# A change to a kernel

A Trainium2 kernel in raw Bass. Each change is traced through the code before it is run; then its result is given, and at the end why.

## The inputs

From the reference program:

~~~python
D_MODEL = 1024
BATCH = 1
SEQ = 2048
DEPTH = 2
BLOCK = 128
MLA_HEADS = 6
MLA_Q_RANK = 192
MLA_KV_RANK = 128
MLA_NOPE = 64
MLA_ROPE = 32
MLA_V = 64
DIFF_HEADS = 4
DIFF_QK = 32
DIFF_V = 64
SWA_HEADS = 6
SWA_KV_HEADS = 2
SWA_DIM = 64
WINDOW = 128
W_MLA = MLA_HEADS * MLA_V
W_DIFF = DIFF_HEADS * DIFF_V
W_SWA = SWA_HEADS * SWA_DIM
D_MIX = W_MLA + W_DIFF + W_SWA
IN_SIZES = (MLA_Q_RANK, MLA_KV_RANK, MLA_ROPE,
            DIFF_HEADS * 2 * DIFF_QK, DIFF_HEADS * 2 * DIFF_QK, W_DIFF,
            W_SWA, SWA_KV_HEADS * SWA_DIM, SWA_KV_HEADS * SWA_DIM,
            D_MIX)
D_IN = sum(IN_SIZES)
REL_BUCKETS = 32
REL_MAX_DIST = 128
BIAS_HEADS = DIFF_HEADS + SWA_HEADS
ROPE_THETA = 10000.0
DEEPNORM_ALPHA = (2 * DEPTH) ** 0.25
DEEPNORM_BETA = (8 * DEPTH) ** -0.25
kernel_name = "hymba_style_mla_diff_swa_encoder"
_drawn_inputs = setup_inputs
def setup_inputs(seed: int = 0) -> dict:
    key = jax.random.key(seed)
    ks = jax.random.split(key, 14)
    f32 = jnp.float32
    nrm = lambda k, shape, sc: jax.random.normal(k, shape, f32) * sc
    return {
        "x": nrm(ks[0], (BATCH, SEQ, D_MODEL), 1.0),
        "w_in": nrm(ks[1], (DEPTH, D_MODEL, D_IN), D_MODEL ** -0.5),
        "mla_q_norm": 1.0 + nrm(ks[2], (DEPTH, MLA_Q_RANK), 0.02),
        "mla_kv_norm": 1.0 + nrm(ks[3], (DEPTH, MLA_KV_RANK), 0.02),
        "mla_w_uq": nrm(ks[4], (DEPTH, MLA_Q_RANK, MLA_HEADS * (MLA_NOPE + MLA_ROPE)), MLA_Q_RANK ** -0.5),
        "mla_w_ukv": nrm(ks[5], (DEPTH, MLA_KV_RANK, MLA_HEADS * (MLA_NOPE + MLA_V)), MLA_KV_RANK ** -0.5),
        "diff_lambda": nrm(ks[6], (DEPTH, 4, DIFF_QK), 0.1),
        "diff_subln": 1.0 + nrm(ks[7], (DEPTH, DIFF_V), 0.02),
        "swa_sink": nrm(ks[8], (DEPTH, SWA_HEADS), 0.5),
        "rel_bias": nrm(ks[9], (REL_BUCKETS, BIAS_HEADS), 0.3),
        "w_out": nrm(ks[10], (DEPTH, D_MIX, D_MODEL), DEEPNORM_BETA * D_MIX ** -0.5),
        "ln_g": 1.0 + nrm(ks[11], (DEPTH, D_MODEL), 0.02),
        "ln_b": nrm(ks[12], (DEPTH, D_MODEL), 0.02),
    }
def setup_inputs(seed=0):
    import zlib
    import numpy as np
    out = dict(_drawn_inputs(seed))
    spreads = {}
    factors = {'mla_q_norm': 8.0,
     'mla_kv_norm': 8.0,
     'mla_w_uq': 3.834,
     'mla_w_ukv': 3.647,
     'diff_lambda': 8.0,
     'diff_subln': 8.0,
     'swa_sink': 64.0,
     'rel_bias': 4.791}
    for name, (base, spread) in spreads.items():
        noise = np.random.default_rng([zlib.crc32(name.encode()), seed]).standard_normal(out[name].shape)
        drawn = base * np.exp(spread * noise) if base else spread * noise
        out[name] = __import__('jax').numpy.asarray(drawn.astype(out[name].dtype))
    for name, factor in factors.items():
        out[name] = (out[name] * factor).astype(out[name].dtype)
    return out
~~~

## The kernel

This version passes the check below. Parts that the changes do not touch are left out, as marked.

~~~python
import math
from contextlib import ExitStack
import numpy as np
import concourse.bass as bass
from concourse import mybir
ALU = mybir.AluOpType
ACT = mybir.ActivationFunctionType
F32 = mybir.dt.float32
F32R = mybir.dt.float32r
AX = mybir.AxisListType
ds = bass.ds
DEPTH = 2
SEQ = 2048
# ... lines 14 to 32 left out
N_RAW, N_SPLIT = 8, 8
N_TILES = N_RAW + N_SPLIT
# ... lines 35 to 88 left out
def input_projection(shared, layer, c_ident, x, w_in, w_lat, w_val, q_norm, kv_norm, w_uq, w_uk, w_uv, c_rope, c_rope_tok,
# ... lines 90 to 93 left out
    HALF, HB = SEQ // 2, NB // 2
# ... lines 95 to 98 left out
    WSLOTS, SLOTS = 2, 3
# ... lines 100 to 118 left out
    for hf in range(2):
        latent_jobs(2 * hf, 0)
        latent_jobs(2 * hf, 1)
        for t in range(N_TILES):
            g = hf * N_TILES + t
# ... lines 124 to 128 left out
            if t < 2:
                latent_jobs(2 * hf + 1, t)
# ... lines 131 to 134 left out
    def split_count(g):
        return g // N_TILES * N_SPLIT + max(g % N_TILES + 1 - N_RAW, 0)
    with ctx:
# ... lines 138 to 144 left out
        w_raw = sb("w_raw", [P, WSLOTS, KD, P])
        w_hi = sb("w_hi", [P, WSLOTS, KD, P], F32R)
        w_lo = sb("w_lo", [P, WSLOTS, KD, P], F32R)
# ... lines 148 to 180 left out
        w_loaded = [sem(f"w_loaded{n}") for n in range(WSLOTS)]
# ... lines 182 to 211 left out
        def chunk_of_step(b):
            return b // 4 - 1 if b % 4 == 0 and b % HB else None
        with nc.Block() as block:
            @block.sync
            def _(sp):
                def load_x(b):
                    if b:
                        sp.wait_ge(x_turned, b)
                    sp.dma_start(x_rows[:, :], x[b * P:(b + 1) * P, :]).then_inc(x_loaded, 16)
# ... lines 221 to 223 left out
                    sp.dma_start(rope[:, :, :], c_rope[:, :, c * CH:(c + 1) * CH].rearrange("a p n -> p a n")
                                 ).then_inc(rope_loaded, 16)
                def load_w(g):
                    if g >= WSLOTS:
                        sp.wait_ge(w_lo_ready, g - WSLOTS + 1)
                    else:
                        sp.wait_ge(u_lo, 2)
                    sp.dma_start(w_raw[:, g % WSLOTS].rearrange("p k m -> p (k m)"), w_in[layer, g % N_TILES]
                                 ).then_inc(w_loaded[g % WSLOTS], 16)
                def load_group(n):
                    hi, lo, src, part, piece = GROUPS[n]
                    sp.dma_start(pieces[piece], src[layer, :, PIECE * part:PIECE * (part + 1)]
                                 ).then_inc(piece_loaded[piece], 16)
                def store_latent(c, part):
                    at = slice(c * CH, (c + 1) * CH)
                    if part == 0:
                        sp.wait_ge(c_lo_ready, 4 * (c + 1))
                        sp.dma_start(kr_d[:, :, at].rearrange("a r n -> r a n"),
                                     c_turned[RANK_B:RANK_B + ROPE, :, 1, :].bitcast(F32)).then_inc(kr_stored, 16)
                    for kind, t in JOB_PARTS[part]:
                        if (kind, t) in (JOBS[0], JOBS[-1]):
                            u = 2 * part
                            sp.wait_ge(mla_val_copied, 4 * c + u + 2)
                            sp.dma_start(v_d[0:MLA_HEADS, :, 4 * c + u:4 * c + u + 2, :].rearrange(
                                "h p b d -> p h (b d)"), mla_val[:, :, :, :].rearrange("p h b d -> p h (b d)")
                                ).then_inc(mla_val_stored, 16)
                        s = slot_of["lat", c, kind, t]
                        if kind == "turn":
                            sp.wait_ge(rot_lo, 2 * c + t + 1)
                            heads, width, dst = range(4 * t, 4 + 2 * t), ROPE, lambda h: mq_d[h, :, NOPE:, at]
                        else:
                            sp.wait_ge(lat_lo, len(LOWS) * c + low_at[kind, t] + 1)
                            heads, width = range(2 * t, 2 * t + 2), NOPE
                            dst = (lambda h: mq_d[h, :, 0:NOPE, at]) if kind == "query" else (lambda h: mk_d[h, :, :, at])
                        for i, h in enumerate(heads):
                            sp.dma_start(dst(h).rearrange("a r n -> r a n"),
                                         out[i * width:(i + 1) * width, s, :].rearrange("p (a n) -> p a n", a=2)
                                         ).then_inc(out_stored[s], 16)
                def store_values(b):
                    sp.wait_ge(val_copied, b + 1)
                    sp.dma_start(v_d[MLA_HEADS:V_HEADS, :, b - 1:b + 1, :].rearrange("h p b d -> p h (b d)"),
                                 val[:, :, :, :].rearrange("p h b d -> p h (b d)")).then_inc(val_stored, 16)
                def store_tile(g):
                    t = g % N_TILES
                    at = slice(g // N_TILES * HALF, (g // N_TILES + 1) * HALF)
                    sp.wait_ge(tile_out, g + 1)
                    if t < N_RAW:
                        s = slot_of["gate", g]
                        sp.dma_start(raw_d[t, :, at], out[:, s, :]).then_inc(out_stored[s], 16)
                        return
                    rows = slice((t - N_RAW) * P, (t - N_RAW + 1) * P)
                    s = slot_of["high", g]
                    sp.dma_start(split_d[0, rows, at], out[:, s, :]).then_inc(out_stored[s], 16)
                    sp.wait_ge(tile_lo, split_count(g))
                    s = slot_of["low", g]
                    sp.dma_start(split_d[1, rows, at], out[:, s, :]).then_inc(out_stored[s], 16)
                load_x(0)
                if layer == 0:
                    sp.dma_start(ident[:, :], c_ident).then_inc(ident_loaded, 16)
                for n in range(3):
                    load_group(n)
                for n in range(2):
                    sp.dma_start(rope_tok[:, n], c_rope_tok[n]).then_inc(tok_loaded, 16)
                load_x(1)
                sp.wait_ge(group_lo, 1)
                load_group(3)
                for dst, src in ((gains[:, 0:1], q_norm[layer, 0:P, :]), (gains[0:RANK_B, 1:2], q_norm[layer, P:Q_RANK, :]),
                                 (gains[:, 2:3], kv_norm[layer])):
                    sp.dma_start(dst, src).then_inc(u_loaded, 16)
                load_rope(0)
                load_x(2)
                sp.wait_ge(group_lo, 3)
                for hi, lo, raw, gain, src in UPS:
                    sp.dma_start(raw, src).then_inc(u_loaded, 16)
                for hf in range(2):
                    for b in range(hf * HB, (hf + 1) * HB):
                        if b % 2 == 0 and b % HB:
                            store_values(b - 1)
                        if 3 <= b + 2 <= HB or HB + 2 <= b + 2 < NB and hf == 1:
                            load_x(b + 2)
# ... lines 304 to 309 stand in the diff
                            store_latent(c, 1)
                            load_rope(c + 1)
                    store_values((hf + 1) * HB - 1)
                    for t in range(N_TILES):
                        g = hf * N_TILES + t
                        if 1 <= t <= 2:
                            store_latent(2 * hf + 1, t - 1)
                            if g == 2:
# ... lines 318 to 326 stand in the diff
                for s in range(SLOTS):
                    sp.wait_ge(out_stored[s], totals_[s])
            @block.gpsimd
            def _(pool):
                def split_w(g):
                    s = g % WSLOTS
                    pool.wait_ge(w_loaded[s], 16 * (g // WSLOTS + 1))
                    if g >= WSLOTS:
                        pool.wait_ge(tile_psum, 2 * (g - WSLOTS) + 2)
                    nc.gpsimd.tensor_copy(w_hi[:, s], w_raw[:, s]).then_inc(w_hi_ready, 1)
                    pool.wait_ge(w_hi_ready, g + 1)
                    nc.gpsimd.tensor_tensor(w_lo[:, s], w_raw[:, s], w_hi[:, s], ALU.subtract).then_inc(w_lo_ready, 1)
                def turn(c, n):
                    rows = slice(0, P) if n == 0 else slice(0, 2 * ROPE)
                    pool.wait_ge(rot_cut, 4 * c + 2 * n + 2)
                    nc.gpsimd.tensor_tensor(rot_a[rows, :], rot_a[rows, :], rot_b[rows, :], ALU.add).then_inc(rot_sum, 1)
                    pool.wait_ge(rot_sum, 2 * c + n + 1)
                    pool.wait_ge(lat_hi, len(JOBS) * c + job_at["turn", n] + 1)
                    s = slot_of["lat", c, "turn", n]
                    nc.gpsimd.tensor_tensor(out[rows, s, CH:HALF].bitcast(F32R), rot_a[rows, :], out[rows, s, 0:CH],
                                            ALU.subtract).then_inc(rot_lo, 1)
                nc.gpsimd.memset(half_neg[:, :], -0.5).then_inc(neg_set, 1)
                pool.wait_ge(neg_set, 1)
                if layer == 0:
                    nc.gpsimd.memset(ones[:, :], 1.0).then_inc(ones_set, 1)
                    pool.wait_ge(ones_set, 1)
                for hf in range(2):
                    for b in range(hf * HB, (hf + 1) * HB):
                        pool.wait_ge(mean_ready, b + 1)
                        nc.gpsimd.tensor_tensor(inv[:, b, :], mean_sq[:, b, :], half_neg[:, :], ALU.pow
                                                ).then_inc(inv_ready, 1)
                        c = chunk_of_step(b)
                        if c is not None:
                            turn(c, 0)
                            turn(c, 1)
# ... lines 362 to 369 stand in the diff
                def turn_x(b):
                    pe.wait_ge(x_loaded, 16 * (b + 1))
                    if b:
                        pe.wait_ge(x_lo_ready, b)
                    if b == HB:
                        pe.wait_ge(tile_lo, split_count(N_TILES - 4))
                    for k in range(KD):
                        last = nc.tensor.transpose(psum[:, XT + k // 4, k % 4 * P:(k % 4 + 1) * P],
                                                   x_rows[:, k * P:(k + 1) * P], ident[:, :])
                    last.then_inc(x_turned, 1)
                def tokens(bank, at, hi, lo):
                    for k in range(KD):
                        for n, (xt, w) in enumerate(((x_hi, hi), (x_hi, lo), (x_lo, hi))):
                            last = nc.tensor.matmul(psum[:, bank, 0:GROUP], xt[:, k, at], w[:, k, :],
                                                    start=(k == 0 and n == 0), stop=(k == KD - 1 and n == 2))
                    return last
                def latent(c, part):
                    pe.wait_ge(c_lo_ready, 4 * (c + 1))
                    for n in USE_PARTS[part]:
                        kind, at = USES[n]
                        u = c * NU + n
                        if u >= 3:
                            freed, count = use_freed(u - 3)
                            pe.wait_ge(freed, count)
                        if kind == "value":
                            for i, (p, w) in enumerate(((0, ukv_hi), (1, ukv_hi), (0, ukv_lo))):
                                last = nc.tensor.matmul(use_bank(u)[:, 0:KW], c_turned[:, p, 2, at * P:(at + 1) * P],
                                                        w[:, 1, :], start=(i == 0), stop=(i == 2))
                        else:
                            if kind == "key":
                                col, blocks, w_h, w_l = at * P, ((0, 2, P),), ukv_hi, ukv_lo
                            else:
                                col = at * P if kind == "query" else at
                                blocks, w_h, w_l = ((0, 0, P), (1, 1, RANK_B)), uq_hi, uq_lo
                            terms = [(w, p, b) for b in blocks for w, p in ((w_h, 0), (w_h, 1), (w_l, 0))]
                            for i, (w, p, (wb, cb, rows)) in enumerate(terms):
                                last = nc.tensor.matmul(use_bank(u), w[0:rows, wb, col:col + P], c_turned[0:rows, p, cb, :],
                                                        start=(i == 0), stop=(i == len(terms) - 1))
                        last.then_inc(use_psum, 1)
                def tile(g):
                    t, s = g % N_TILES, g % WSLOTS
                    pe.wait_ge(w_lo_ready, g + 1)
                    if t >= 4:
                        if t - 4 < N_RAW:
                            pe.wait_ge(tile_out, g - 3)
                        else:
                            pe.wait_ge(tile_lo, split_count(g - 4))
                    elif t >= 2:
                        for u in range(3):
                            freed, count = use_freed((2 * (g // N_TILES) + 2) * NU - 3 + u)
                            pe.wait_ge(freed, count)
                    for ch in range(2):
                        for k in range(KD):
                            for n, (w, xt) in enumerate(((w_hi, x_hi), (w_hi, x_lo), (w_lo, x_hi))):
                                last = nc.tensor.matmul(psum[:, 2 * (g % 4) + ch, :], w[:, s, k, :],
                                                        xt[:, k, ch * CH:(ch + 1) * CH],
                                                        start=(k == 0 and n == 0), stop=(k == KD - 1 and n == 2))
                        last.then_inc(tile_psum, 1)
                if layer == 0:
                    pe.wait_ge(ident_loaded, 16)
                turn_x(0)
                for hf in range(2):
                    for b in range(hf * HB, (hf + 1) * HB):
                        at = slice(b % HB * P, (b % HB + 1) * P)
                        pe.wait_ge(x_lo_ready, b + 1)
                        if b == 0:
                            pe.wait_ge(group_lo, 2)
                        else:
                            pe.wait_ge(scaled, b)
                        if b == HB:
                            pe.wait_ge(tile_lo, split_count(N_TILES - 3))
                        tokens(LAT, at, wl_hi, wl_lo).then_inc(l_psum, 1)
                        if (b + 1) % HB:
                            turn_x(b + 1)
                        c = chunk_of_step(b)
                        if c is not None:
                            if c == 0:
                                pe.wait_ge(u_lo, NUP)
                            if c == 2:
                                pe.wait_ge(tile_lo, split_count(N_TILES - 1))
# ... lines 450 to 460 left out
                        if b == HB:
                            pe.wait_ge(tile_lo, split_count(N_TILES - 2))
# ... lines 463 to 466 left out
                    for t in range(N_TILES):
                        g = hf * N_TILES + t
                        if hf == 0 and t == N_TILES - 1:
                            turn_x(HB)
                        if 1 <= t <= 2:
                            latent(2 * hf + 1, t - 1)
                        if t == 1:
                            pe.wait_ge(val_copied, (hf + 1) * HB)
                        tile(g)
            @block.scalar
            def _(act):
                def x_high(b):
                    at = slice(b % HB * P, (b % HB + 1) * P)
                    act.wait_ge(x_turned, b + 1)
                    if b >= HB:
                        act.wait_ge(tile_psum, 2 * N_TILES - 1 + (b % HB >= 4))
# ... lines 483 to 527 left out
                for hf in range(2):
                    for b in range(hf * HB, (hf + 1) * HB):
# ... lines 530 to 541 left out
                        if (b + 1) % HB:
# ... lines 543 to 563 left out
                    for t in range(N_TILES):
                        g = hf * N_TILES + t
                        if 1 <= t <= 2:
                            latent(2 * hf + 1, t - 1)
                        if g == N_TILES - 1:
                            x_high(HB)
# ... lines 570 to 578 left out
            def _(dve):
                def x_low(b):
                    at = slice(b % HB * P, (b % HB + 1) * P)
# ... lines 582 to 621 left out
                for hf in range(2):
                    for b in range(hf * HB, (hf + 1) * HB):
# ... lines 624 to 647 left out
                        if (b + 1) % HB:
# ... lines 649 to 660 left out
                    for t in range(N_TILES):
                        g = hf * N_TILES + t
                        if t == 1:
                            latent(2 * hf + 1)
                        if t < N_RAW:
                            continue
                        if g == N_TILES - 1:
                            x_low(HB)
# ... lines 669 to 676 left out
def latent_attention(shared, layer, tables, mq_d, mk_d, kr_d, v_d, o_d):
# ... lines 678 to 680 left out
    HALF = SEQ // 2
# ... lines 682 to 687 left out
    with ctx:
# ... lines 689 to 738 left out
        with nc.Block() as block:
# ... lines 740 to 810 left out
            def _(pe):
                def sweep(g):
# ... lines 813 to 819 left out
                    elif g >= 6:
# ... lines 821 to 1038 left out
def diff_attention(shared, layer, lam_vecs, split_d, v_d, band_d, side_d, block_d, o_d, totals):
# ... lines 1040 to 1043 left out
    HALF = SEQ // 2
    SLOTS, TURN, PV = 3, 6, 7
# ... lines 1046 to 1518 left out
def output_projection(shared, layer, x, raw_d, o_d, totals, subln, w_out, ln_g, ln_b, c_pairs, dst):
# ... lines 1520 to 1528 left out
    with ctx:
# ... lines 1530 to 1562 left out
        with nc.Block() as block:
            @block.sync
            def _(sp):
# ... lines 1566 to 1570 left out
                def load_w(k):
                    sp.dma_start(w_raw[:, k % RAW, :], w_out[layer, k * P:(k + 1) * P, :]).then_inc(w_loaded[k % RAW], 16)
                def load_x(n):
                    sp.dma_start(x_in[:, n % 2, :], x[n * P:(n + 1) * P, :]).then_inc(x_loaded[n % 2], 16)
# ... lines 1575 to 1582 left out
                for k in range(RAW):
                    load_w(k)
                load_chunk(1)
                for k in range(RAW, KD):
                    sp.wait_ge(w_lo_ready, k - RAW + 1)
                    load_w(k)
                for n in range(2):
                    load_x(n)
                for c in range(NCO):
# ... lines 1592 to 1594 left out
                    for n in range(TB * c, TB * (c + 1)):
                        if n >= 1:
                            store(n - 1)
                        if 1 <= n and n + 1 < NB:
                            sp.wait_ge(summed, n)
                            load_x(n + 1)
# ... lines 1601 to 1824 left out
def kernel(**inputs):
# ... lines 1826 to 1829 left out
    w_in = a["w_in"][:, :, columns].reshape(DEPTH, KD, P, N_TILES, P)
# ... lines 1831 to 1836 left out
    arrays = {
        "x": a["x"].reshape(SEQ, D),
        "w_in": w_in.transpose(0, 3, 2, 1, 4).reshape(DEPTH, N_TILES, P, KD * P),
# ... lines 1840 to 1863 left out
~~~

## The check

Each version is built for the chip and then run in the instruction-level simulator with its race detector on. The run must end, and the outputs must be finite and agree with the reference within bounds. A version can fail by a data race, a semaphore race, a deadlock, NaN or inf, wrong values, a read of memory that it has not written, or a refusal by the build. The simulator fills memory that was never written with NaN and refuses most reads of bytes that still belong to an earlier tile.

## Change 1, to the kernel above

~~~diff
--- before.py
+++ after.py
@@ -304,6 +304,8 @@
                         if b == 3:
                             for g in range(WSLOTS):
                                 load_w(g)
+                        if b % HB == HB - 1:
+                            load_w(hf * N_TILES + WSLOTS)
                         c = chunk_of_step(b)
                         if c is not None:
                             store_latent(c, 0)
@@ -318,9 +320,9 @@
                                 load_rope(2)
                         if g == N_TILES - 1:
                             load_x(HB + 1)
+                        elif g + WSLOTS + 1 < 2 * N_TILES:
+                            load_w(g + WSLOTS + 1)
                         store_tile(g)
-                        if g + WSLOTS < 2 * N_TILES:
-                            load_w(g + WSLOTS)
                 sp.wait_ge(kr_stored, 16 * NCH)
                 sp.wait_ge(val_stored, 16 * HB)
                 sp.wait_ge(mla_val_stored, 32 * NCH)
@@ -362,8 +364,9 @@
                         elif b % HB in (5, 6):
                             split_w(hf * N_TILES + b % HB - 5)
                     turn(2 * hf + 1, 0)
+                    split_w(hf * N_TILES + WSLOTS)
                     turn(2 * hf + 1, 1)
-                    for t in range(WSLOTS, N_TILES):
+                    for t in range(WSLOTS + 1, N_TILES):
                         split_w(hf * N_TILES + t)
             @block.tensor
             def _(pe):
~~~

### Trace

1. The diff, hunk by hunk.
 - Sync, token steps: at `b % HB == HB - 1` it adds `load_w(hf * N_TILES + WSLOTS)`. This touches `w_raw` slot 0, `w_loaded[0]`, and a wait on `w_lo_ready`.
 - Sync, tile loop: `load_w(g + WSLOTS)` after `store_tile(g)` becomes `load_w(g + WSLOTS + 1)` before it, as an `elif` of `g == N_TILES - 1`.
 - Pool: `split_w(hf * N_TILES + WSLOTS)` moves between `turn(2 * hf + 1, 0)` and `turn(2 * hf + 1, 1)`. The later loop starts at `WSLOTS + 1`.

2. Is each tile loaded once, in order? Here HB=8, N_TILES=16, WSLOTS=2. At b=3 tiles 0 and 1 load; at b=7 tile 2. In the tile loop g=0 gives 3, g=1 gives 4, and g=14 gives 17. At g=15 the `if` takes `load_x(9)` and no load. At b=15 tile 18 loads; g=16 gives 19, g=28 gives 31, and g=29 would give 32, which is refused. The sequence 0..31 has no gap or repeat, and `w_in[layer, g % N_TILES]` stays within 0..15.

3. Does the pool split the same set in order? For hf=0: 0 and 1 at b=5 and 6, then 2, then 3..15. For hf=1: 16 and 17 at b=13 and 14, then 18, then 19..31. `pool.wait_ge(w_hi_ready, g + 1)` therefore still matches the count.

4. Can an early load overwrite `w_raw` while it is read? `sp.wait_ge(w_lo_ready, g - WSLOTS + 1)` for tile 2 asks for 1, which is the end of `split_w(0)`. That split's copy is finished too, by the `w_hi_ready` wait before the subtract. Tile 18 asks for 17, the end of `split_w(16)`. Tile 31 asks for 30, the end of `split_w(29)`. Each slot's last readers are done before its DMA issues.

5. Can two DMAs fill one semaphore? Tile 2 adds to `w_loaded[0]` only after `split_w(0)` passed its wait for 16, so 32 can come only from both. At tile 18 the pool wants 160, and nine earlier even tiles gave 144, all consumed. The Trainium skill's DMA page warns that two in-flight DMAs sharing a semaphore can satisfy a wait early; here each slot has only one in flight.

6. Are `w_hi` and `w_lo` still protected from the tensor engine? `split_w(2)` waits for `tile_psum` 2, both halves of tile 0. `split_w(18)` waits for 34, both halves of tile 16. The moved split carries its own wait.

7. Does the moved split close a cycle with `turn(1, 1)`? PE order is tile 0, latent(1,0), tile 1, latent(1,1), tile 2. `split_w(2)` needs tile 0, which needs only `w_lo_ready` 1, and the load issued at b=7. It needs nothing from `turn(1, 1)`. Tile 1 needs `w_lo_ready` 2, reached at b=6. `turn(1, 1)` therefore follows, then `split_w(3)` with `tile_psum` 4. For hf=1, tile 16 needs `w_lo_ready` 17, reached at b=13, so `split_w(18)` proceeds likewise.

8. Can the sync queue block at b=7 or b=15? At b=7 it waits on the split of pool step 5. The x load for block 8 was issued at b=6, and `load_x(9)` is not issued until g=15. Pool step 5 needs `mean_ready` 6 and the turns of chunk 0, whose stores sync issued at b=4. At b=15 the last x load went out at b=13, and chunk 2's stores at b=12, so `split_w(16)` can finish; tile 16's load went out at g=13.

9. Can a load placed before `store_tile(g)` starve the output slots? `load_w(g + 3)` needs `split_w(g + 1)`, hence tile g-1 on PE. For t >= 4 that tile waits only for outputs of tile g-5, whose slot needs stores already issued. At g=1, `load_w(4)` needs `split_w(2)`, behind `turn(1, 0)`; `store_latent(1, 0)` comes earlier in that trip. At g=2, `load_w(5)` needs `split_w(3)`, behind `turn(1, 1)`; `store_latent(1, 1)` is also earlier. At g=0 the count 2 already stands. The slot table's order tile 0, latent(1,0), tile 1, latent(1,1) is the store order still. JOB_PARTS is left out, but both parts precede the waits that depend on them.

10. Across halves: `load_w(17)` at g=14 asks for 16, meaning `split_w(15)`, which needs tile 13 and a load issued at g=12. At g=15 `load_x(9)` waits for `x_turned` 9 from `turn_x(8)`, issued before tile 15; that is free of the stores of tile 15.

11. No operand, shape or space changes. The riskiest access is the b=15 DMA into slot 0, closed by `w_lo_ready` 17; the riskiest ordering is `load_w(4)` before `store_tile(1)`, closed by the moved split, which stands behind `turn(1, 0)` but ahead of `turn(1, 1)`. The forecast is a pass.

Verdict before the run: it passes the check (chance of passing: 94 in 100).

### Result

The version passed the check. It also gave the right result on a Trainium2 chip.

## Why change 1 passed

A near version deadlocked:

~~~text
DeadlockException: Deadlock detected!
simulate(): machine quiescent with 41 timeline(s) still parked — deadlock:
  core 0 I-139: parked on SemWait { wait: SyncWait { sync_type: semaphore, id: 117, ant_name: Some("in0_w_lo_ready"), wait_mode: sem_ge_imm, wait_value: Some(3), wait_reg: None }, receive_overhead_ns: 0 }
  core 0 I-1404: parked on SemWait { wait: SyncWait { sync_type: semaphore, id: 136, ant_name: Some("in0_lat_lo"), wait_mode: sem_ge_imm, wait_value: Some(9), wait_reg: None }, receive_overhead_ns: 29 }
~~~

From that version to this one:

~~~diff
--- before.py
+++ after.py
@@ -315,12 +315,12 @@
                     for t in range(N_TILES):
                         g = hf * N_TILES + t
+                        if 1 <= t <= 2:
+                            store_latent(2 * hf + 1, t - 1)
+                            if g == 2:
+                                load_rope(2)
                         if g == N_TILES - 1:
                             load_x(HB + 1)
                         elif g + WSLOTS + 1 < 2 * N_TILES:
                             load_w(g + WSLOTS + 1)
-                        if 1 <= t <= 2:
-                            store_latent(2 * hf + 1, t - 1)
-                            if g == 2:
-                                load_rope(2)
                         store_tile(g)
                 sp.wait_ge(kr_stored, 16 * NCH)
@@ -365,6 +365,7 @@
                             split_w(hf * N_TILES + b % HB - 5)
                     turn(2 * hf + 1, 0)
+                    split_w(hf * N_TILES + WSLOTS)
                     turn(2 * hf + 1, 1)
-                    for t in range(WSLOTS, N_TILES):
+                    for t in range(WSLOTS + 1, N_TILES):
                         split_w(hf * N_TILES + t)
             @block.tensor
~~~

The place most easily broken is g=1 of the tile loop. There `load_w(4)` waits for `w_lo_ready` 3, the end of `split_w(2)`, before sync may issue `store_tile(1)`.

The near version parked on `in0_w_lo_ready` with value 3, and `load_w(4)` asks for it. Its `load_w(g + WSLOTS + 1)` stood before `store_latent(2 * hf + 1, t - 1)`, and its pool ran `turn(1, 0)` and `turn(1, 1)` before `split_w(2)`. The latent results share three output slots. Sync held back the chunk 1 stores that free them, while the pool could not reach the split without finishing turns that depend on latent work. The parked `in0_lat_lo` wait for 9 fits stalled latent work. Its exact place in the chain is likely only, as the slot table is left out.

This version issues `store_latent(1, 0)` before `load_w(4)`, and `split_w(2)` follows only `turn(1, 0)`. `turn(1, 1)` most likely belongs to part 1 (`JOB_PARTS` is left out), which the tensor engine starts after tile 1. The split itself needs `tile_psum` 2, from tile 0.

The buffers stay safe because `load_w` waits for the subtract two tiles back, and `split_w` waits for both halves of that tile's matmuls. The deciding rule comes from the code: no queue may wait for a count whose producer needs work later on that queue.

The trace in hindsight. The forecast was right. Steps 7 and 9 decided it: they tested the moved split against `turn(1, 1)` and the early load against the latent stores, and step 11 named `load_w(4)`.

Step 9 is false in "For t >= 4 that tile waits only for outputs of tile g-5". The tile also waits for `w_lo_ready`, and at t=4 tile g-1 has t=3, which waits through `use_freed` instead. Neither closes a cycle, as the run shows.

Step 9's slot order, and the claim that both parts precede their dependent waits, rested on left-out lines. The passing run settles both for this version. Whether either half of the near version's edit alone would end the deadlock is not run.

To carry over. When a load that waits for another engine moves ahead of stores on the same queue, follow that engine's program order back to the awaited increment and check that nothing before it needs a slot those stores free.
